# A change to a kernel

A Trainium2 kernel in raw Bass. Each change is traced through the code before it is run; then its result is given, and at the end why.

## The inputs

From the reference program:

~~~python
D_MODEL = 1024
BATCH = 1
SEQ = 512
DEPTH = 1
N_META = 16
SSM_WIDTH = 1024
SSM_GROUP = 16
SSM_GROUPS = SSM_WIDTH // SSM_GROUP
SSM_STATE = 64
DT_MIN = 1e-3
DT_MAX = 1e-1
HGRN_WIDTH = 1024
HGRN_HEAD_DIM = 128
HGRN_HEADS = HGRN_WIDTH // HGRN_HEAD_DIM
HGRN_CHUNK = 16
D_FF = 2816
CONV_WIDTH = 3
EPS = 1e-6
IN_COLS = SSM_WIDTH + 4 * HGRN_WIDTH + 2 * D_MODEL
GRID_W = 64
N_MEM = 256
HEAD_DIM = 64
NA_HEADS = 6
NA_WIDTH = NA_HEADS * HEAD_DIM
NA_WIN_ROWS = 8
NA_WIN_COLS = 16
RW_HEADS = 6
RW_WIDTH = RW_HEADS * HEAD_DIM
DECAY_LORA = 64
AAA_LORA = 64
GATE_LORA = 128
MEM_HEADS = 4
MEM_WIDTH = MEM_HEADS * HEAD_DIM
N_BRANCH = 3
N_EXPERTS = 16
EC_CAPACITY = 2
EXPERT_FF = 2 * D_MODEL
RMS_EPS = 1e-6
GN_EPS = 64e-5
IN_WIDTHS = (NA_WIDTH, NA_WIDTH, NA_WIDTH, RW_WIDTH, RW_WIDTH, RW_WIDTH, DECAY_LORA, AAA_LORA, GATE_LORA, MEM_WIDTH, D_MODEL, D_MODEL, D_MODEL)
D_IN = sum(IN_WIDTHS)
_drawn_inputs = setup_inputs
def setup_inputs(seed=0):
    out = dict(first_inputs(seed))
    for name, value in second_inputs(seed + 1).items():
        if name != "x":
            out[name + "_2"] = value
    return out
def setup_inputs(seed=0):
    import zlib
    import numpy as np
    out = dict(_drawn_inputs(seed))
    spreads = {}
    factors = {'ssm_lambda_re': 64.0,
     'ssm_b_re': 3.042,
     'ssm_b_im': 3.367,
     'ssm_c_re': 3.165,
     'ssm_c_im': 3.294,
     'hgrn_norm_g': 4.797,
     'ffn_norm_g': 2.764,
     'conv_b': 4.631,
     'norm_mix_g_2': 3.333,
     'norm_mem_g_2': 8.0,
     'na_rpb_2': 32.689,
     'rw_mu_w_2': 25.702,
     'rw_w2_2': 2.913,
     'rw_a0_2': 3.421,
     'rw_k_k_2': 55.52,
     'rw_k_a_2': 5.349,
     'rw_ln_g_2': 44.136,
     'rw_ln_b_2': 58.128,
     'norm_ffn_g_2': 11.905,
     'norm_final_g_2': 7.766}
    for name, (base, spread) in spreads.items():
        noise = np.random.default_rng([zlib.crc32(name.encode()), seed]).standard_normal(out[name].shape)
        drawn = base * np.exp(spread * noise) if base else spread * noise
        out[name] = jnp.asarray(drawn.astype(out[name].dtype))
    for name, factor in factors.items():
        out[name] = (out[name] * factor).astype(out[name].dtype)
    return out
~~~

## The kernel

This version passes the check below. Parts that the changes do not touch are left out, as marked.

~~~python
from contextlib import ExitStack
import itertools
import numpy as np
import concourse.bass as bass
from concourse import mybir
P = 128
ALU = mybir.AluOpType
ACT = mybir.ActivationFunctionType
F32 = mybir.dt.float32
X = mybir.AxisListType.X
D_MODEL = 1024
KT = D_MODEL // P
SEQ = 512
N_META = 16
LEN = SEQ + N_META
# ... lines 16 to 19 left out
def opener(nc, ctx, stage):
    free = sorted(nc.free_semaphores)
    half = len(free) // 2
# ... lines 23 to 30 left out
    def sb(name, shape, dt=F32):
        return ctx.enter_context(nc.sbuf_tensor(f"{stage}_{name}", shape, dt))
    def ps(name, shape):
        return ctx.enter_context(nc.psum_tensor(f"{stage}_{name}", shape, F32))
# ... lines 35 to 40 left out
    nc.tensor.matmul(to, w_high, x_low, start=start, stop=False)
    nc.tensor.matmul(to, w_low, x_high, start=False, stop=False)
    return nc.tensor.matmul(to, w_high, x_high, start=False, stop=stop)
def project_chain(nc, stage, steps, out_dram, x_first, w, w_high, w_low, res, e, x_raw, x_high, x_low, gain, gain_dram, sq_sum, w_next, w_next_high, w_next_low,
# ... lines 45 to 55 left out
    with ExitStack() as ctx:
# ... lines 57 to 81 left out
        w_ready = sem("w_ready")
# ... lines 83 to 87 left out
        stored = sem("stored")
# ... lines 89 to 103 left out
        with nc.Block() as block:
# ... lines 105 to 166 left out
            def _(act):
# ... lines 168 to 181 left out
                for g, (n, j) in enumerate(slots):
                    s = g % 2
                    _, _, epilogue, _, goes_to = steps[n]
                    if g + 1 < len(slots):
                        split_w_high(g + 1)
                    if j == 1 and n + 1 < len(steps) and steps[n + 1][0] is not None:
# ... lines 188 to 204 left out
                    if goes_to == "out":
                        act.dma_start(out_dram.rearrange("(m p) t -> p m t", p=P)[:, tiles(j)],
                                      res[:, tiles(j)]).then_inc(stored, 16)
# ... lines 208 to 225 left out
                act.wait_ge(stored, 16 * per_step)
            @block.vector
            def _(dve):
                def split_w_low(g):
# ... lines 230 to 233 left out
                    nc.vector.tensor_tensor(w_low[:, g % 2, 0:kt], w[:, g % 2, 0:kt], w_high[:, g % 2, 0:kt].bitcast(F32),
                                            ALU.subtract).then_inc(w_ready, 1)
                def split_x_low(n, k):
                    dve.wait_ge(x_high_ready, x_before[n] + k + 1)
                    nc.vector.tensor_tensor(x_lows[n % 2][:, k], (x_raw if n >= 1 else x_first)[:, k], x_highs[n % 2][:, k].bitcast(F32),
                                            ALU.subtract).then_inc(x_ready, 1)
# ... lines 240 to 243 left out
                for g, (n, j) in enumerate(slots):
                    s = g % 2
                    _, _, epilogue, _, goes_to = steps[n]
# ... lines 247 to 249 left out
                    if j == 1 and n + 1 < len(steps) and steps[n + 1][0] is not None:
# ... lines 251 to 256 left out
                    if n >= 1 and steps[n - 1][4] == "x":
# ... lines 258 to 262 left out
                    elif epilogue == "gate_add":
                        nc.vector.tensor_tensor(flat(gate[:, s]), y_of(s), flat(gate[:, s]), ALU.mult).then_inc(gated, 1)
                        dve.wait_ge(gated, sum(steps[i][2] == "gate_add" for i, _ in slots[:g + 1]))
# ... lines 266 to 269 left out
                    if goes_to == "x":
                        dve.wait_ge(x_high_ready, x_before[n + 1] + nm * (j + 1))
                        nc.vector.tensor_tensor(x_lows[(n + 1) % 2][:, tiles(j)], to,
                                                x_highs[(n + 1) % 2][:, tiles(j)].bitcast(F32),
                                                ALU.subtract).then_inc(x_ready, nm)
                    if goes_to == "out":
                        for k in range(nm * j, nm * j + nm):
                            dve.wait_ge(next_high_ready, k + 1)
                            nc.vector.scalar_tensor_tensor(x_low[:, k], res[:, k], gain[:, k:k + 1], x_high[:, k].bitcast(F32),
                                                           ALU.mult, ALU.subtract).then_inc(next_ready, 1)
# ... lines 280 to 288 left out
                        if j in (1, 2):
                            dve.wait_ge(w_next_high_ready, j)
                            nc.vector.tensor_tensor(w_next_low[:, j - 1], w_next[:, j - 1], w_next_high[:, j - 1].bitcast(F32),
                                                    ALU.subtract).then_inc(w_next_ready, 1)
def conv_gated_ffn(nc, stage, x_dram, x_high, x_low, sq_sum, w, w_high, w_low, w_up_dram, conv_w_dram, conv_b_dram, w_down_dram,
# ... lines 294 to 303 left out
    with ExitStack() as ctx:
# ... lines 305 to 316 left out
        w_ready = sem("w_ready")
# ... lines 318 to 329 left out
        out_ready = sem("out_ready")
# ... lines 331 to 345 left out
        with nc.Block() as block:
            @block.sync
            def _(sp):
                sp.dma_start(gains[:], gains_dram).then_inc(gains_loaded, 16)
                for n in range(4, items + 2):
                    s = n % 2
                    if n < items:
                        sp.wait_ge(w_ready, n - 3)
# ... lines 354 to 361 left out
                    if n >= FT + 3 and (n - FT - 3) % 2 == 0:
# ... lines 363 to 365 left out
                        else:
                            sp.wait_ge(out_ready, m - 1)
                        sp.dma_start(res_of(m), x_dram[m * P:(m + 1) * P, first:]).then_inc(res_loaded[m % 2], 16)
                sp.wait_ge(w_ready, items - 3)
# ... lines 370 to 372 left out
            def _(pe):
                for t in range(1, FT):
                    s = t % 2
                    if t >= 2:
                        pe.wait_ge(w_ready, t - 1)
                        pe.wait_ge(y_ready, t - 1)
                    for g in range(2):
                        for h in range(halves):
                            for k in range(kt):
                                tokens = slice(h * hw, (h + 1) * hw)
                                done = three_passes(nc, prod[:, s, g, h, 0:hw], w_high[:, s, g, k], w_low[:, s, g, k],
                                                    x_high[:, k, tokens], x_low[:, k, tokens], k == 0, k == kt - 1)
                    done.then_inc(prod_ready, 1)
                for n in range(FT, items):
                    m, half = divmod(n - FT, 2)
                    pe.wait_ge(w_ready, n - 1)
                    if half == 0:
                        if m < 2:
                            pe.wait_ge(y_ready, FT - 1 + m)
                        else:
                            pe.wait_ge(out_ready, m - 1)
                    high, low = piece_of(w_high, n % 2), piece_of(w_low, n % 2)
# ... lines 395 to 403 left out
            def _(act):
# ... lines 405 to 435 left out
                for m in range(kt):
                    if m < kt - 1:
                        split_w_high(FT + 2 * m + 2)
                    if m >= 1:
                        act.wait_ge(out_ready, m)
# ... lines 441 to 449 left out
            def _(dve):
                nc.vector.memset(y[:], 0.0).then_inc(consts_ready, 1)
                dve.wait_ge(consts_ready, 1)
                def split_w_low(n):
# ... lines 454 to 457 left out
                    if n < FT:
                        nc.vector.tensor_tensor(w_low[:, s], w[:, s], w_high[:, s].bitcast(F32), ALU.subtract).then_inc(w_ready, 1)
                    else:
                        nc.vector.tensor_tensor(piece_of(w_low, s), piece_of(w, s), piece_of(w_high, s).bitcast(F32),
                                                ALU.subtract).then_inc(w_ready, 1)
                def split_hidden_low(t):
                    dve.wait_ge(a_high_ready, t + 1)
                    nc.vector.tensor_tensor(a_low[:, t], hidden[:, t % 2], a_high[:, t].bitcast(F32), ALU.subtract).then_inc(a_ready, 1)
# ... lines 466 to 498 left out
                for m in range(kt):
                    if m < kt - 1:
                        split_w_low(FT + 2 * m + 2)
                    if m >= 1:
                        dve.wait_ge(next_high_ready, m)
                        nc.vector.scalar_tensor_tensor(next_low[:, m - 1], h[:, m - 1], gain_both[:, m - 1:m],
                                                       next_high[:, m - 1].bitcast(F32), ALU.mult, ALU.subtract).then_inc(next_low_ready, 1)
                    if m < kt - 1:
                        split_w_low(FT + 2 * m + 3)
                    else:
                        for n in range(2):
                            dve.wait_ge(first_high_ready, n + 1)
                            nc.vector.tensor_tensor(first_low[:, n], first_w[:, n], first_high[:, n].bitcast(F32),
                                                    ALU.subtract).then_inc(first_low_ready, 1)
                    dve.wait_ge(prod_ready, FT + 2 * m + 1)
                    dve.wait_ge(res_loaded[m % 2], 16 * (m // 2 + 1))
                    nc.vector.tensor_tensor(h[:, m], prod[:, m % 2, 0, 0, 0:TO], res_of(m), ALU.add).then_inc(out_ready, 1)
# ... lines 516 to 530 left out
GATE_TILES = 2 * D_MODEL // P
HALF_PAIRS = PAIRS // 2
COLS = CHUNKS
def in_and_s5_weights(nc, stage, x_dram, gain_dram, w_dram, lam_dram, b_dram, c_dram, d_dram, eye_dram, ident_dram, ident,
# ... lines 535 to 537 left out
    with ExitStack() as ctx:
# ... lines 539 to 543 left out
        w_high = sb("w_high", [P, 2, KT, P], F32R)
        w_low = sb("w_low", [P, 2, KT, P], F32R)
# ... lines 546 to 549 left out
        part, turned_in, scanned, state = chain_parts(-(-nc.sbuf_base // 32) * 32)
# ... lines 551 to 566 left out
        w_ready = sem("w_ready")
# ... lines 568 to 574 left out
        out_ready = sem("out_ready")
        stored = [sem(f"stored{s}") for s in range(2)]
# ... lines 577 to 608 left out
        with nc.Block() as block:
            @block.sync
            def _(sp):
                sp.dma_start(gain[:], gain_dram).then_inc(gain_loaded, 16)
                for n in range(IN_TILES):
                    if n >= 2:
                        sp.wait_ge(w_ready, n - 1)
# ... lines 616 to 621 left out
                    if S5_SLOT_U <= n < S5_SLOT_U + CHUNK:
                        j = n - S5_SLOT_U
                        for s in range(2):
                            sp.wait_ge(stored[s], 16)
# ... lines 626 to 640 left out
            def _(pe):
                def products(n):
                    s = n % 2
                    pe.wait_ge(w_ready, n + 1)
                    if n == 3:
                        pe.wait_ge(scale_log, 1)
                    elif n in (4, 5):
                        pe.wait_ge(out_ready, n - 3)
                    elif n >= 6:
                        pe.wait_ge(out_ready, n - 1)
                    for h in range(2):
                        tokens = slice(h * half_t, (h + 1) * half_t)
                        for k in range(KT):
                            if n == 0 and h == 0:
                                pe.wait_ge(x_ready, k + 1)
                            done = three_passes(nc, bank[:, banks_of(n) + h, 0:half_t], w_high[:, s, k], w_low[:, s, k],
# ... lines 657 to 718 left out
            def _(act):
# ... lines 720 to 733 left out
                def store(n):
                    act.wait_ge(out_ready, n + 1)
                    to = u_dram[n * P:(n + 1) * P, :] if n < KT else p_dram[(n - KT) * P:(n - KT + 1) * P, :]
                    act.dma_start(to, out[:, n % 2]).then_inc(stored[n % 2], 16)
# ... lines 738 to 784 left out
                for s in range(2):
                    act.wait_ge(stored[s], 16 * (IN_TILES // 2 - s))
            @block.vector
            def _(dve):
# ... lines 789 to 795 left out
                def mul_complex(o_re, o_im, x_re, x_im, w_re, w_im, w1, w2):
# ... lines 797 to 802 left out
                    nc.vector.tensor_tensor(o_re, o_re, w1, ALU.subtract).then_inc(setup, 1)
# ... lines 804 to 806 left out
                def times_in_place(re, im, w_re, w_im, w1, w2):
# ... lines 808 to 815 left out
                    nc.vector.tensor_tensor(re, re, w1, ALU.subtract).then_inc(setup, 1)
# ... lines 817 to 831 left out
                def coefficients():
# ... lines 833 to 850 left out
                    tt(co_im, co_im, t0, ALU.subtract)
                    tt(co_im, co_im, den, ALU.mult)
                    step(nc.vector.tensor_scalar(neg_im, a_im, -1.0, None, ALU.mult))
                def next_power(after, before, w_re, w_im, hf):
# ... lines 855 to 860 left out
                    nc.vector.tensor_tensor(after[:, RE], after[:, RE], tmp[:, IM], ALU.subtract).then_inc(setup, 1)
# ... lines 862 to 910 left out
                def split_w_low(n):
# ... lines 912 to 914 left out
                    nc.vector.tensor_tensor(w_low[:, n % 2], w[:, n % 2], w_high[:, n % 2].bitcast(F32),
                                            ALU.subtract).then_inc(w_ready, 1)
                def finish(n):
                    s = n % 2
                    dve.wait_ge(y_ready, n + 1)
                    if 2 <= n < IN_TILES - 1:
                        dve.wait_ge(stored[s], 16 * (n // 2))
# ... lines 922 to 924 left out
                    if n < KT:
                        nc.vector.tensor_tensor(
                            out[:, s].rearrange("p (t h c) -> p h c t", t=CHUNK, h=2),
                            y.rearrange("p h (c t) -> p h c t", t=CHUNK),
                            scale[:].rearrange("p h (c t) -> p h c t", t=CHUNK), ALU.mult).then_inc(out_ready, 1)
                    else:
                        to = out[:, s] if n < IN_TILES - 1 else last_out[:]
                        nc.vector.tensor_tensor(to.rearrange("p (h t) -> p h t", h=2), y, scale[:],
                                                ALU.mult).then_inc(out_ready, 1)
# ... lines 934 to 940 left out
                def first_states(m):
# ... lines 942 to 951 left out
                    nc.vector.tensor_tensor(turned_in[:, IM], part[:, RE, IM], part[:, IM, RE], ALU.subtract).then_inc(setup, 1)
# ... lines 953 to 965 left out
                    nc.vector.tensor_tensor(state[:, m, RE, :, 1:COLS + 1], part[:, RE, RE], part[:, IM, IM],
                                            ALU.subtract).then_inc(setup, 1)
# ... lines 968 to 1011 left out
                for k in range(KT):
# ... lines 1013 to 1015 left out
                    nc.vector.scalar_tensor_tensor(x_low[:, k], x_raw[:, k], gain[:, k:k + 1], x_high[:, k].bitcast(F32),
                                                   ALU.mult, ALU.subtract).then_inc(x_ready, 1)
# ... lines 1018 to 1037 left out
def s5_tail(nc, stage, u_dram, first_u, ident, wbt, toep, ca, s_mag, table, out_dram, early_loads, gate_w, gate_w_high, gate_w_low,
            last_dram, last_out, part, turned_in, scanned, state):
    GROUPS = 8
    with ExitStack() as ctx:
# ... lines 1042 to 1059 left out
        stored = [sem(f"stored{s}") for s in range(2)]
# ... lines 1061 to 1068 left out
        with nc.Block() as block:
            @block.sync
            def _(sp):
# ... lines 1072 to 1076 left out
                for m in range(KT):
# ... lines 1078 to 1082 left out
                    sp.dma_start(out_dram[m * P:(m + 1) * P, :], o[:, m % 2]).then_inc(stored[m % 2], 16)
                for s in range(2):
                    sp.wait_ge(stored[s], 16 * KT // 2)
# ... lines 1086 to 1137 left out
            def _(act):
# ... lines 1139 to 1142 left out
                for m in range(KT):
# ... lines 1144 to 1154 left out
                    if m >= 2:
                        act.wait_ge(stored[m % 2], 16 * (m // 2))
# ... lines 1157 to 1163 left out
            def _(dve):
# ... lines 1165 to 1169 left out
                for m in range(2, KT):
# ... lines 1171 to 1183 left out
                    nc.vector.tensor_tensor(turned_in[:, IM], part[:, RE, IM], part[:, IM, RE], ALU.subtract).then_inc(
# ... lines 1185 to 1198 left out
                    nc.vector.tensor_tensor(state[:, m % 2, RE, :, 1:COLS + 1], part[:, RE, RE], part[:, IM, IM],
                                            ALU.subtract).then_inc(state_ready, 1)
                    nc.vector.tensor_tensor(state[:, m % 2, IM, :, 1:COLS + 1], part[:, RE, IM], part[:, IM, RE],
                                            ALU.add).then_inc(state_ready, 1)
                for n in range(2):
                    dve.wait_ge(gate_w_high_ready, n + 1)
                    nc.vector.tensor_tensor(gate_w_low[:, n], gate_w[:, n], gate_w_high[:, n].bitcast(F32),
                                            ALU.subtract).then_inc(gate_w_ready, 1)
HEADS = 8
HCHUNK = 16
HCHUNKS = LEN // HCHUNK
def hgrn2(nc, stage, p_dram, first_f, lb, gain_dram, ident_dram, mask_dram, out_dram, x_high, x_low, x_scale, w_dram, w, w_high, w_low,
          gates_dram, og, v, next_loads, next_w, next_w_high, next_w_low):
    SUPER = 2 * HCHUNK
    tiles = [P] * (LEN // P) + ([LEN % P] if LEN % P else [])
    nt = len(tiles)
# ... lines 1215 to 1217 left out
    GROUP = 2 * nt
    LATE = GROUP + 1
    units = [(h, i) for h in range(HEADS) for i in range(nt)]
    U = len(units)
    with ExitStack() as ctx:
        sb, ps, sem = opener(nc, ctx, stage)
        later_f = sb("f", [P, HEADS - 2, LEN])
# ... lines 1225 to 1228 left out
        q = sb("q", [P, HEADS, LEN])
        logs = sb("logs", [P, HEADS, LEN])
# ... lines 1231 to 1234 left out
        before = sb("before", [P, 2, HCHUNKS])
        decay = sb("decay", [P, 2, per_head])
        resets = sb("resets", [P, LEN])
        low = sb("low", [P, 2, HEADS])
# ... lines 1239 to 1245 left out
        o_tok = sb("o_tok", [P, LATE + 2, P])
        o_scaled = sb("o_scaled", [P, 2, P])
        squares = sb("squares", [P, P])
        total = sb("total", [P, U])
        inverse = sb("inverse", [P, U])
# ... lines 1251 to 1254 left out
        f_loaded = {h: sem(f"f_loaded{h}") for h in range(2, HEADS)}
        qv_loaded = [sem(f"qv_loaded{h}") for h in range(HEADS)]
# ... lines 1257 to 1287 left out
        out_ready = sem("out_ready")
        stored = sem("stored")
# ... lines 1290 to 1295 left out
        w_ready = sem("w_ready")
        gate_made = sem("gate_made")
        gate_scaled = sem("gate_scaled")
        gate_stored = [sem(f"gate_stored{s}") for s in range(2)]
        def kv_of(j):
            return (bank[:, 2, 2 * P:3 * P], bank[:, 1, P:2 * P], bank[:, 4, 0:P], bank[:, 5, 0:P])[j]
        half_t = KEPT // 2
# ... lines 1303 to 1312 stand in the diff
            return first_f[:, h] if h < 2 else later_f[:, h - 2]
        def rows(part, h):
            at = part * D_MODEL + h * P
            return p_dram[at:at + P, :]
        def span(i):
            return slice(i * P, i * P + tiles[i])
        def states_before(n):
            return sum(per_tile for _, i in units[:n] if i < nt - 1)
        def kvs_through(n):
            return sum(1 for _, i in units[:n + 1] if i < nt - 1)
        def by_chunk(a):
            return a.rearrange("p (c t) -> p c t", t=HCHUNK)
        with nc.Block() as block:
            @block.sync
            def _(sp):
                def load_w(g):
                    sp.dma_start(w[:, g % 2].rearrange("p k m -> p (k m)"), w_dram[g * P:(g + 1) * P, :]).then_inc(w_loaded[g % 2], 16)
                for h in range(HEADS):
# ... lines 1331 to 1337 left out
                    if h >= 1:
                        sp.dma_start(q[:, h - 1], rows(0, h - 1)).then_inc(qv_loaded[h - 1], 16)
                        sp.dma_start(v[:, h - 1], rows(2, h - 1)).then_inc(qv_loaded[h - 1], 16)
                sp.dma_start(q[:, HEADS - 1], rows(0, HEADS - 1)).then_inc(qv_loaded[HEADS - 1], 16)
                sp.dma_start(v[:, HEADS - 1], rows(2, HEADS - 1)).then_inc(qv_loaded[HEADS - 1], 16)
                for h in range(HEADS):
# ... lines 1344 to 1350 stand in the diff
                        sp.dma_start(gates_dram[(g - 3) * P:(g - 2) * P, :], gate[:, (g - 3) % 2]).then_inc(gate_stored[(g - 3) % 2], 16)
                sp.wait_ge(exps_ready, 3 * HEADS)
                sp.wait_ge(qk_ready, QK_PARTS * HEADS)
                for n, (dst, src) in enumerate(next_loads):
                    sp.dma_start(dst, src).then_inc(next_loaded if n else next_w_loaded, 16)
                for h in range(HEADS - 2):
                    sp.wait_ge(out_ready, nt * (h + 1))
                    sp.dma_start(out_dram[h * P:(h + 1) * P, :], og[:, h]).then_inc(stored, 16)
# ... lines 1359 to 1367 stand in the diff
                    sp.wait_ge(gate_stored[s], 16 * GATE_TILES // 2)
            @block.scalar
            def _(act):
                act.wait_ge(bound_diff, 1)
                nc.scalar.activation(low[:, 0], low[:, 1], ACT.Sigmoid).then_inc(bound_sig, 1)
                def sigmoid(h):
# ... lines 1374 to 1376 left out
                def output_gate(h):
                    act.wait_ge(og_loaded, 16 * HEADS)
                    nc.scalar.activation(og[:, h], og[:, h], ACT.Silu).then_inc(gate_ready, 1)
# ... lines 1380 to 1402 left out
                def take_output(n):
# ... lines 1404 to 1409 left out
                    if n >= LATE + 2:
                        act.wait_ge(o_scaled_ready, n - LATE - 1)
                    nc.scalar.copy(o_tok[0:m, n % (LATE + 2)], bank[0:m, 3, 0:P]).then_inc(o_ready, 1)
# ... lines 1413 to 1417 left out
                def scale(n):
# ... lines 1419 to 1423 left out
                    nc.scalar.activation(o_scaled[0:m, n % 2], o_tok[0:m, n % (LATE + 2)], ACT.Copy,
# ... lines 1425 to 1439 left out
                for n in range(U + LATE):
                    if n + 2 < U:
                        copy_turned(n + 2)
                    if n < U:
# ... lines 1444 to 1446 left out
                    if n == U + 4:
                        act.wait_ge(next_w_loaded, 16)
                        nc.scalar.copy(next_w_high, next_w).then_inc(next_w_high_ready, 1)
                    if GROUP <= n <= U and n % GROUP == 0:
                        roots(n // GROUP - 1)
                    if n >= LATE:
                        scale(n - LATE)
                    for half in range(halves_through(n - 1), halves_through(n)):
                        if half % 2 and half // 2 + 2 < GATE_TILES:
# ... lines 1456 to 1465 left out
                    if n < U:
                        h, i = units[n]
                        if i == 1 and 1 <= h < HEADS - 1:
                            exponentials(h + 1)
            @block.gpsimd
            def _(pool):
                def prepare(h):
# ... lines 1473 to 1476 left out
                    if h >= 2:
                        pool.wait_ge(turn_made, nt * (h - 1))
                        pool.wait_ge(scores_made, nt * (h - 1))
                        pool.wait_ge(o_made, nt * (h - 1))
# ... lines 1481 to 1494 left out
                for h in range(HEADS):
                    prepare(h)
            @block.vector
            def _(dve):
# ... lines 1499 to 1505 left out
                nc.vector.tensor_tensor(low[:, 1], lb[:, 0], lb[:, 1], ALU.subtract).then_inc(bound_diff, 1)
# ... lines 1507 to 1521 left out
                def rests(h):
# ... lines 1523 to 1530 left out
                    nc.vector.tensor_tensor(by_chunk(logs[:, h]), ends[:, s].unsqueeze(2).broadcast_to([P, HCHUNKS, HCHUNK]),
                                            by_chunk(cum[:, s]), ALU.subtract).then_inc(rest_ready, 1)
# ... lines 1533 to 1541 left out
                def masked_scores(n):
                    m = tiles[units[n][1]]
                    dve.wait_ge(scores_made, n + 1)
                    if n >= 2:
                        dve.wait_ge(o_made, n - 1)
                    nc.vector.tensor_tensor(scores[0:m, n % 2, 0:m], bank[0:m, 2, 0:m], mask[0:m, 0:m], ALU.mult).then_inc(
                        scores_ready, 1)
                def chain(n):
                    h, i = units[n]
                    if i == nt - 1:
# ... lines 1552 to 1570 left out
                    of = slice(GROUP * g, GROUP * (g + 1))
                    nc.vector.reciprocal(inverse[:, of], inverse[:, of]).then_inc(inverted, 1)
                def finish(n):
                    h, i = units[n]
                    m = tiles[i]
                    dve.wait_ge(back_made, n + 1)
# ... lines 1577 to 1587 stand in the diff
                        dve.wait_ge(gate_stored[g % 2], 16 * (g // 2))
                    nc.vector.tensor_tensor(gate[:, g % 2, h * half_t:(h + 1) * half_t], bank[:, 6 + h, 0:half_t], gate_scale[:, h],
                                            ALU.mult).then_inc(gate_scaled, 1)
                bounded(0)
                bounded(1)
                running_sums(0)
                scale_gate(0, 0)
                rests(0)
                running_sums(1)
                scale_gate(0, 1)
                rests(1)
                pair_decays(0)
# ... lines 1600 to 1617 stand in the diff
                        dve.wait_ge(next_w_high_ready, 1)
                        nc.vector.tensor_tensor(next_w_low, next_w, next_w_high.bitcast(F32), ALU.subtract).then_inc(
                            next_w_ready, 1)
                    if 1 <= n < 3:
                        for h in range(2 + 3 * (n - 1), 5 + 3 * (n - 1)):
                            bounded(h)
                    if n < U:
                        h, i = units[n]
                        if i == 0 and 1 <= h < HEADS - 1:
                            running_sums(h + 1)
                        if i == 1 and 1 <= h < HEADS - 1:
# ... lines 1629 to 1639 stand in the diff
                    h, i = units[n]
                    m = tiles[i]
                    pe.wait_ge(qk_ready, QK_PARTS * h + 1)
                    pe.wait_ge(qv_loaded[h], 32)
                    if n >= 1:
                        pe.wait_ge(turn_ready, n)
# ... lines 1646 to 1658 left out
                def key_values(n):
# ... lines 1660 to 1662 left out
                    if i == nt - 1:
                        return
                    pe.wait_ge(scores_ready, n + 1)
                    pe.wait_ge(out_ready, max(0, n - LATE - 1))
# ... lines 1667 to 1691 left out
                def turn_back(n):
                    m = tiles[units[n][1]]
                    pe.wait_ge(o_scaled_ready, n + 1)
                    if n >= 1:
                        pe.wait_ge(out_ready, n)
                    nc.tensor.transpose(bank[:, 1, 0:m], o_scaled[0:m, n % 2], ident[0:m, 0:m]).then_inc(back_made, 1)
                def gate_products(first, last):
# ... lines 1699 to 1705 stand in the diff
                        done = three_passes(nc, bank[:, 6 + h, 0:half_t], w_high[:, g % 2, k], w_low[:, g % 2, k],
                                            x_high[:, k, tokens], x_low[:, k, tokens], k == 0, k == KT - 1)
                        if k == KT - 1:
                            done.then_inc(gate_made, 1)
                gate_products(0, first_groups)
                pe.wait_ge(params_loaded, 48)
# ... lines 1712 to 1716 left out
                for n in range(U + LATE + 1):
                    if n + 2 < U:
                        turn(n + 2)
                    gate_products(groups_through(n - 1), groups_through(n))
                    if n + 1 < U:
                        make_scores(n + 1)
                    if n >= LATE + 1:
                        turn_back(n - LATE - 1)
                    if n < U:
                        output(n)
                    if n + 1 < U:
# ... lines 1728 to 1746 left out
def attentions(nc, stage, na_q, na_k, na_v, first_bias, ident, mem_q_dram, mem_kv_dram, bias_dram, y_rw, w_dram, x_high, x_low, w, w_high, w_low):
# ... lines 1748 to 1752 left out
    U = len(pairs)
    NA_U = CT["na"] * QT
    v_tiles = [("na", t, j) for t in range(QT) for j in range(2)] + [("mem", 0, j) for j in range(2)]
    with ExitStack() as ctx:
# ... lines 1757 to 1765 left out
        low = sb("low", [P, U, 2])
        total = sb("total", [P, U, 2])
        inverse = sb("inverse", [P, U, 2])
# ... lines 1769 to 1801 left out
        with nc.Block() as block:
# ... lines 1803 to 1813 left out
            def _(pe):
# ... lines 1815 to 1874 left out
                for n in range(U):
                    if n + AHEAD < U:
                        scores(n + AHEAD)
                    if n + 1 < U:
# ... lines 1879 to 1881 left out
            def _(pool):
                for n in range(U):
# ... lines 1884 to 1888 left out
            def _(dve):
# ... lines 1890 to 1924 left out
                def split_rw_low(x):
                    dve.wait_ge(rw_high_ready, x + 1)
                    k = len(outs) + x
                    nc.vector.tensor_tensor(x_low[:, k], y_rw[:, x], x_high[:, k].bitcast(F32), ALU.subtract).then_inc(rw_low_ready, 1)
                def split_w_low():
                    dve.wait_ge(w_high_ready, 1)
                    nc.vector.tensor_tensor(w_low[:, 0], w[:, 0], w_high[:, 0].bitcast(F32), ALU.subtract).then_inc(w_low_ready, 1)
                def split_low(o):
                    kind, c = outs[o]
                    dve.wait_ge(x_high_ready, o + 1)
                    nc.vector.tensor_tensor(x_low[:, o], y[kind][:, c], x_high[:, o].bitcast(F32), ALU.subtract).then_inc(x_low_ready, 1)
                for n in range(U):
                    if n + AHEAD < U:
                        soften(n + AHEAD)
                    if n + AHEAD - 1 < U:
                        weigh(n + AHEAD - 1)
                    finish(n)
                    if n >= QT and n % QT == 2:
                        split_low(n // QT - 1)
# ... lines 1944 to 1947 left out
                split_low(len(outs) - 1)
            @block.scalar
            def _(act):
# ... lines 1951 to 1979 left out
                for n in range(U):
                    if n + AHEAD - 1 < U:
                        exponentials(n + AHEAD - 1)
                    if n + 1 < U:
# ... lines 1984 to 2032 left out
def front(nc, stage, h, gains, gain_both, gain_squared, first_high, first_low, w_dram, par_dram, mu_l_dram, lora_dram, ident_dram, x_high, x_low, scale, ident, raw, raw_l, out,
          ar, bh, kh, v, bonus, ends, lat_g, x_dram, p_dram, w, w_high, w_low, masks_dram, tri_dram, lowers, flats, sweep):
# ... lines 2035 to 2037 left out
    with ExitStack() as ctx:
# ... lines 2039 to 2071 left out
        w_ready = sem("w_ready")
# ... lines 2073 to 2079 left out
        out_ready = sem("out_ready")
        x_made = sem("x_made")
        x_stored = sem("x_stored")
        stored = [sem(f"stored{s}") for s in range(2)]
# ... lines 2084 to 2130 left out
        with nc.Block() as block:
            @block.sync
            def _(sp):
# ... lines 2134 to 2142 left out
                for n in range(2, tiles + 2):
                    if n >= 4:
                        sp.wait_ge(w_ready, n - 3)
# ... lines 2146 to 2186 left out
            def _(pe):
                def products(n):
                    s = n % 2
                    high, low = (first_high, first_low) if n < 2 else (w_high, w_low)
# ... lines 2191 to 2195 left out
                    if n >= 2:
                        pe.wait_ge(w_ready, n - 1)
                    if n >= 4:
                        pe.wait_ge(out_ready, n - 3)
# ... lines 2200 to 2265 left out
            def _(act):
# ... lines 2267 to 2284 left out
                def store(n):
                    m = n - RW_TILES
                    act.wait_ge(out_ready, n + 1)
                    act.dma_start(p_dram[m * P:(m + 1) * P, :], out[:, m % 2]).then_inc(stored[m % 2], 16)
                def prepare(d, i):
                    if i == 0:
# ... lines 2291 to 2295 left out
                        act.wait_ge(out_ready, FRONT_K + RW_X)
# ... lines 2297 to 2318 left out
                    if i == 3:
                        act.wait_ge(out_ready, FRONT_R + RW_X)
# ... lines 2321 to 2323 left out
                        if d == 1:
                            act.wait_ge(out_ready, FRONT_GATE + 1)
# ... lines 2326 to 2341 left out
                    if i == 9:
                        act.wait_ge(out_ready, FRONT_V + RW_X)
# ... lines 2344 to 2372 left out
                for s in range(2):
                    act.wait_ge(stored[s], 16 * ((tiles - RW_TILES + 1 - s) // 2))
            @block.vector
            def _(dve):
# ... lines 2377 to 2381 left out
                def split_x_low(k):
                    dve.wait_ge(x_high_ready, 1)
                    nc.vector.scalar_tensor_tensor(x_low[:, k], h[:, k], gain_both[:, k:k + 1], x_high[:, k].bitcast(F32),
                                                   ALU.mult, ALU.subtract).then_inc(x_low_ready, 1)
                def split_w_low(n):
# ... lines 2387 to 2389 left out
                    nc.vector.tensor_tensor(w_low[:, n % 2], w[:, n % 2], w_high[:, n % 2].bitcast(F32),
                                            ALU.subtract).then_inc(w_ready, 1)
# ... lines 2392 to 2407 left out
                def finish(n):
# ... lines 2409 to 2422 left out
                    else:
                        m = n - RW_TILES
                        to = out[:, m % 2]
                        if m >= 2:
                            dve.wait_ge(stored[m % 2], 16 * (m // 2))
                    nc.vector.tensor_tensor(to, bank[:, n % 4], scale[:], ALU.mult).then_inc(out_ready, 1)
# ... lines 2429 to 2569 left out
def rwkv7(nc, stage, ar, bh, kh, v, bonus, ends, lat_g, ident, par_dram, g2_dram, masks_dram, eyes_dram, tri_dram, x_high, x_low, scale,
          w_dram, mem_dram, mem_gain_dram, p_dram, kv_dram, mem, mem_high, mem_low, na_loads, w, w_high, w_low, flat, sweep):
    T = SEQ
    TM = N_MEM
    groups = [(d, i) for d in range(2) for i in range(T // P)]
    G = len(groups)
    heads_all = 2 * RW_X
    kv_tiles = range(SIDE_FIRST, SIDE_FIRST + MEM_TILES)
    with ExitStack() as ctx:
# ... lines 2579 to 2616 left out
        w_ready = sem("w_ready")
        side_made = sem("side_made")
        out_ready = sem("out_ready")
        stored = [sem(f"stored{s}") for s in range(2)]
# ... lines 2621 to 2663 left out
        def tile_of(g):
            d, i = groups[g]
# ... lines 2666 to 2699 left out
        with nc.Block() as block:
            @block.sync
            def _(sp):
                def load_w(n):
                    if n > 2:
                        sp.wait_ge(w_ready, n - 2)
# ... lines 2706 to 2734 left out
            def _(act):
# ... lines 2736 to 2740 left out
                def store(n):
                    act.wait_ge(out_ready, n + 1)
                    to, made = stores_to(n)
                    act.dma_start(to, made).then_inc(stored[n % 2], 16)
# ... lines 2745 to 2836 left out
                for s in range(2):
                    act.wait_ge(stored[s], 16 * ((SIDE_TILES + 1 - s) // 2))
            @block.tensor
            def _(pe):
                def side(slot):
                    for q in range(SIDE_UPTO[slot], SIDE_UPTO[slot + 1]):
                        n, k = divmod(q, KT)
                        s = n % 2
                        if k == 0:
                            if n >= 1:
                                pe.wait_ge(w_ready, n)
                            if n >= 2:
                                pe.wait_ge(out_ready, n - 1)
# ... lines 2850 to 2852 left out
                        if n in kv_tiles:
                            done = three_passes(nc, bank[:, s, 0:TM], w_high[:, s, k], w_low[:, s, k], mem_high[:, k],
                                                mem_low[:, k], k == 0, k == KT - 1)
                        else:
                            done = three_passes(nc, bank[:, s], w_high[:, s, k], w_low[:, s, k], x_high[:, k], x_low[:, k],
# ... lines 2858 to 3019 left out
            def _(dve):
# ... lines 3021 to 3139 left out
                def rest(s, d):
# ... lines 3141 to 3185 left out
def merge_and_router(nc, stage, x_high, x_low, w, w_high, w_low, gate_dram, x_dram, w_dram, gain_dram, router_dram, constants,
# ... lines 3187 to 3192 left out
    with ExitStack() as ctx:
# ... lines 3194 to 3210 left out
        w_ready = sem("w_ready")
# ... lines 3212 to 3378 left out
def expert_ffn(nc, stage, acc, xg, router_parts, square_sums, select, ident, slots, gain, late_parts, first_down, gate_dram, up_dram,
# ... lines 3380 to 3390 left out
    GROUP = P // 4
    with ExitStack() as ctx:
# ... lines 3393 to 3454 left out
        stored = sem("stored")
# ... lines 3456 to 3864 left out
def two_blocks(nc, d, out_dram):
# ... lines 3866 to 3881 left out
    with ExitStack() as keep:
# ... lines 3883 to 3917 left out
        with nc.sbuf_tensor("hgrn_early", [P, early_place // 4 + 6 * D_MODEL + 2 * LEN + 2 * HEADS - nc.sbuf_base // 4], F32), \
                nc.sbuf_tensor("hgrn_og", [P, HEADS, LEN], F32) as og, \
                nc.sbuf_tensor("hgrn_v", [P, HEADS, LEN], F32) as v:
# ... lines 3921 to 3932 left out
    with ExitStack() as keep:
# ... lines 3934 to 3939 left out
        w_high = keep.enter_context(nc.sbuf_tensor("ffn_w_high", [P, 2, 2, KT, P], F32R))
        w_low = keep.enter_context(nc.sbuf_tensor("ffn_w_low", [P, 2, 2, KT, P], F32R))
# ... lines 3942 to 3945 left out
        with nc.sbuf_tensor("merge_e", [P, 2, 2, KEPT], F32) as merge_e, \
                nc.sbuf_tensor("merge_early", [P, merge_end // 4 - nc.sbuf_base // 4], F32):
# ... lines 3948 to 3966 left out
    with late, ExitStack() as keep:
        x_high, x_low = next_high, next_low
        keep.enter_context(nc.sbuf_tensor("front_x_room", [P, 2 * KT * SEQ + (x_place - nc.sbuf_base) // 4], F32))
# ... lines 3970 to 3983 left out
        with ExitStack() as recurrent:
            def kept(name, *shape, dt=F32):
                return recurrent.enter_context(nc.sbuf_tensor(f"rw_{name}", [P, *shape], dt))
# ... lines 3987 to 3997 left out
            w_low = kept("w_low", 2, KT, P, dt=F32R)
# ... lines 3999 to 4013 left out
        w_high = keep.enter_context(nc.sbuf_tensor("merge_2_w_high", [P, 2, KT, P], F32R))
        w_low = keep.enter_context(nc.sbuf_tensor("merge_2_w_low", [P, 2, KT, P], F32R))
        attentions(nc, "att", na_q, na_k, na_v, first_bias, ident, q_mem, kv, d["na_bias"], bonus, d["w_merge_2"], x_high, x_low, w, w_high, w_low)
        def kept_late(name, shape):
            return late.enter_context(nc.sbuf_tensor(name, shape, F32, side="right"))
# ... lines 4019 to 4026 left out
        late_parts = [kept_late("scatter", [P, 2, SEQ]), kept_late("hot_aff", [P, 2, SEQ // P, 2, CAPACITY]),
                      kept_late("ye", [P, 2, 512]),
                      late.enter_context(nc.sbuf_tensor("hot_odd", [P, SEQ // P, 4 * CAPACITY], mybir.dt.float32r, side="right"))]
# ... lines 4030 to 4117 left out
~~~

## The check

Each version is built for the chip and then run in the instruction-level simulator with its race detector on. The run must end, and the outputs must be finite and agree with the reference within bounds. A version can fail by a data race, a semaphore race, a deadlock, NaN or inf, wrong values, a read of memory that it has not written, or a refusal by the build. The simulator fills memory that was never written with NaN and refuses most reads of bytes that still belong to an earlier tile.

## Change 1, to the kernel above

~~~diff
--- before.py
+++ after.py
@@ -1303,10 +1303,11 @@
         gate_scale = x_scale[:].rearrange("p h t -> p (h t)")[:, SKIP:].rearrange("p (h t) -> p h t", h=2)
         groups = 2 * KT
         first_groups = 2 * groups
-        steps = U + LATE - 4
+        tail_groups = 3 * (LATE + 1)
+        unit_groups = GATE_TILES * groups - first_groups - tail_groups
         def groups_through(n):
-            rest = GATE_TILES * groups - first_groups
-            return first_groups + min(rest, max(0, n + 1) * rest // steps)
+            within = unit_groups * min(max(0, n + 1), U) // U
+            return first_groups + within + tail_groups * max(0, n + 1 - U) // (LATE + 1)
         def halves_through(n):
             return groups_through(n) // KT
         def f(h):
@@ -1344,7 +1345,7 @@
                     sp.dma_start(og[:, h], rows(3, h)).then_inc(og_loaded, 16)
                 for g in range(3, GATE_TILES):
                     if g >= 4:
-                        sp.wait_ge(w_ready, g - 3)
+                        sp.wait_ge(w_ready, 2 * (g - 3))
                     load_w(g)
                     if g >= 3:
                         sp.wait_ge(gate_scaled, 2 * (g - 2))
@@ -1359,9 +1360,10 @@
                 for g in range(GATE_TILES - 3, GATE_TILES):
                     sp.wait_ge(gate_scaled, 2 * (g + 1))
                     sp.dma_start(gates_dram[g * P:(g + 1) * P, :], gate[:, g % 2]).then_inc(gate_stored[g % 2], 16)
-                for h in range(HEADS - 2, HEADS):
-                    sp.wait_ge(out_ready, nt * (h + 1))
-                    sp.dma_start(out_dram[h * P:(h + 1) * P, :], og[:, h]).then_inc(stored, 16)
+                    if g != GATE_TILES - 2:
+                        h = HEADS - 2 if g == GATE_TILES - 3 else HEADS - 1
+                        sp.wait_ge(out_ready, nt * (h + 1))
+                        sp.dma_start(out_dram[h * P:(h + 1) * P, :], og[:, h]).then_inc(stored, 16)
                 sp.wait_ge(next_loaded, 16 * (len(next_loads) - 1))
                 sp.wait_ge(stored, 16 * HEADS)
                 for s in range(2):
@@ -1577,11 +1579,12 @@
                     dve.wait_ge(gate_ready, h + 1)
                     nc.vector.scalar_tensor_tensor(og[:, h, span(i)], bank[:, 1, 0:m], gain[:, 0:1], og[:, h, span(i)],
                                                    ALU.mult, ALU.mult).then_inc(out_ready, 1)
-                def split_low(g):
+                def split_low(g, half):
                     dve.wait_ge(w_high_ready, g - 1)
                     dve.wait_ge(gate_made, 2 * (g - 1))
-                    nc.vector.tensor_tensor(w_low[:, g % 2], w[:, g % 2], w_high[:, g % 2].bitcast(F32), ALU.subtract).then_inc(
-                        w_ready, 1)
+                    ks = slice(KT // 2 * half, KT // 2 * (half + 1))
+                    nc.vector.tensor_tensor(w_low[:, g % 2, ks], w[:, g % 2, ks], w_high[:, g % 2, ks].bitcast(F32),
+                                            ALU.subtract).then_inc(w_ready, 1)
                 def scale_gate(g, h):
                     dve.wait_ge(gate_made, 2 * g + h + 1)
                     if g >= 2 and h == 0:
@@ -1600,18 +1603,21 @@
                 pair_decays(1)
                 dve.wait_ge(params_loaded, 48)
                 scale_gate(1, 0)
-                split_low(2)
+                split_low(2, 0)
+                split_low(2, 1)
                 scale_gate(1, 1)
                 masked_scores(0)
                 for n in range(U + LATE + 1):
                     if n < U:
                         chain(n)
+                    for half in range(halves_through(n - 1), halves_through(n)):
+                        scale_gate(half // 2, half % 2)
+                    if n + 1 < U:
+                        masked_scores(n + 1)
                     if GROUP < n <= U + 1 and n % GROUP == 1:
                         inverses(n // GROUP - 1)
-                    if n + 1 < U:
-                        masked_scores(n + 1)
-                    if n == 2:
-                        split_low(3)
+                    if n in (1, 2):
+                        split_low(3, n - 1)
                     if n >= LATE + 1:
                         finish(n - LATE - 1)
                     if n == U + 5:
@@ -1629,11 +1635,10 @@
                             rests(h + 1)
                         if i == 2 and 1 <= h < HEADS - 1:
                             pair_decays(h + 1)
-                    for half in range(halves_through(n - 1), halves_through(n)):
-                        scale_gate(half // 2, half % 2)
-                    for half in range(halves_through(n - 3), halves_through(n - 2)):
-                        if half % 2 and half // 2 + 2 < GATE_TILES:
-                            split_low(half // 2 + 2)
+                    for part in range(2):
+                        for half in range(halves_through(n - 2 - part), halves_through(n - 1 - part)):
+                            if half % 2 and half // 2 + 2 < GATE_TILES:
+                                split_low(half // 2 + 2, part)
             @block.tensor
             def _(pe):
                 def turn(n):
@@ -1699,7 +1704,7 @@
                     for at in range(first, last):
                         g, h, k = at // groups, at // KT % 2, at % KT
                         if at % groups == 0 and g >= 2:
-                            pe.wait_ge(w_ready, g - 1)
+                            pe.wait_ge(w_ready, 2 * (g - 1))
                         if k == 0 and g >= 1:
                             pe.wait_ge(gate_scaled, 2 * g + h - 1)
                         tokens = slice(SKIP + h * half_t, SKIP + (h + 1) * half_t)
~~~

### Trace

1. Hunks in order.
 - Schedule: `steps` is removed. `tail_groups`, `unit_groups` and a new `groups_through` pace the gate products of `hgrn2` (banks 6 and 7).
 - SP: `load_w(g)` waits for `2 * (g - 3)` on `w_ready`.
 - SP tail: the stores of `og` heads 6 and 7 move into the loop of the last gate stores.
 - DVE: `split_low` takes a `half` and writes four of the eight k slices of `w_low`, with one increment each.
 - DVE before the loop: `split_low(2, 0)` and `split_low(2, 1)`.
 - DVE loop: `scale_gate` moves ahead of `masked_scores`, `inverses` moves behind it, and `split_low(3, ...)` runs at n = 1 and 2.
 - DVE loop end: the splits run one and two steps after the halves they follow.
 - PE: the wait becomes `2 * (g - 1)`.

2. Constants. LEN = 528, so nt = 5, U = 40, GROUP = 10, LATE = 11. GATE_TILES = 16, `groups` = 16, total 256, `first_groups` = 32, `tail_groups` = 36, `unit_groups` = 188. `groups_through(-1)` = 32. At n = 0 it is 36, at n = 2 it is 46, at n = 3 it is 50, at n = 39 it is 220. It then grows by 3 a step: 223 at 40, 226 at 41, 253 at 50, 256 at 51. The PE and DVE loops run n = 0..51, so all 256 groups and all 32 halves are covered. Negative arguments clamp to 32, so nothing repeats halves 0..3, which `scale_gate` handles before the loop.

3. Does ACT, whose loop stops at n = 50, still split every high part? The last needed half is 27 (g = 15), complete at 224 groups, which is n = 41. Yes.

4. `w_ready` counts. Before the loop it reaches 2, and n = 1 and n = 2 make it 4. Half 5 completes at n = 3, so `split_low(4, 0)` runs at n = 4 and part 1 at n = 5. PE asks for 2(g-1), exactly both parts of tiles 2..g. Could part 0 of a tile overtake part 1 of the one before? Odd halves are 16 groups apart and a step adds at most 5, so they are at least three steps apart. The last, g = 15, lands at n = 42 and 43.

5. Buffer reuse. `split_low(g, half)` waits `gate_made >= 2 * (g - 1)`, meaning both halves of g-2 are multiplied before either piece of slot g % 2 is overwritten. `ks` gives 0:4 and 4:8, together the full KT. For `load_w(g)`, 2(g-3) is both parts of tiles 2..g-2, so the earlier `w` slot has been read by DVE. DVE in turn waited for `w_high_ready`. At g = 4 the wait is 2, met before the loop. The operands keep their dtype and partitions; only the k range shrinks.

6. Can PE enter tile g before DVE can supply it? If half 2(g-2)+1 completes in step m, `groups_through(m)` is at most 16(g-1)+4. Entering g needs 16g+1, at least 13 more, hence step m+3 or later. DVE issues part 1 in step m+2. Its preceding instructions there need scores, gate halves and `back_made` from PE steps up to m+2. Tile 3 is entered in PE step 3, and its second part is issued in DVE step 2. No cycle.

7. Gate banks. PE starts (g, h) after `gate_scaled >= 2 * g + h - 1`, the count including (g-1, h). Starting half j+2 needs at least 5 groups beyond the step that completed j, so it falls in a later step. DVE step s depends only on PE step s or earlier.

8. The moved `scale_gate` sits before `masked_scores(n + 1)`. PE step n runs `turn(n + 2)`, then the gate products, then `make_scores(n + 1)`, so the gate half is ready first. The preceding key-values step needs `masked_scores(n)` from DVE step n-1 and `out_ready` n-12, also from step n-1. Closed.

9. `inverses` behind `masked_scores`: at step 11 ACT's `scale(0)` may need it. `masked_scores(12)` needs 13 `scores_made` from PE step 11 and `o_made` 11 from PE step 10. `copy_turned(12)` is in ACT step 10, and `copy_turned(13)` precedes `scale` in step 11. `roots(0)` is in ACT step 10. On the printed lines, nothing before `inverses(0)` needs `scale(0)`.

10. Gate output slots. `scale_gate(g, 0)` waits for `16 * (g // 2)`. For g = 14 (n = 43) that needs store 12, which SP issues at loop g = 15 after `w_ready` 24 and `gate_scaled` 26, both reached by n = 37. For g = 15 (n = 49) store 13 is needed, behind `out_ready` 30. `finish(29)` gives that at n = 41, and `gate_scaled` 28 also comes at n = 41. Store 13 is issued before the new `out_ready` 35 wait, so that wait cannot block it.

11. SP tail: g = 13 adds head 6, g = 14 adds none, g = 15 adds head 7. With six earlier heads that is 8 stores, matching `16 * HEADS`. Each head store keeps its `nt * (h + 1)` wait. The closing gate waits of 128 match eight stores per slot.

12. `split_low(3, 0)` at n = 1 needs `w_high_ready` 2, and `bounded(2..4)` follows it on DVE. Where ACT splits high tile 3, and whether logs waiting on those bounded heads precede it, is in left-out lines. A hold-up could arise there, but no printed line shows one.

13. Next-stage weights: ACT copies at n = 44 and DVE subtracts at n = 45, while gate products now last to 51 instead of 46. They overlapped before as well, and the addresses are left out. SP issues the loads after the same kind of waits as before.

14. Forecast: a pass. The riskiest new access is the half-tile write of `w_low`, closed by `dve.wait_ge(gate_made, 2 * (g - 1))` on the write side and `pe.wait_ge(w_ready, 2 * (g - 1))` on the read side. The remaining doubt is a deadlock around tile 3's earlier split.

Verdict before the run: it passes the check (chance of passing: 86 in 100).

### Result

The version passed the check. It also gave the right result on a Trainium2 chip.

## Why change 1 passed

A near version deadlocked:

~~~text
DeadlockException: Deadlock detected!
simulate(): machine quiescent with 5 timeline(s) still parked — deadlock:
  Core 0: DVE waits for PE, PE waits for DVE.
  Core 0: DVE is stuck at I-5181 (EventSemaphore, just before kernel.py:1549): hgrn_scores_made (Sem134) is 4 and must be >= 5. PE I-6208 (Matmult, kernel.py:1661) would add 1, but comes 9 instructions after I-6197, where PE is stuck; 35 more instructions would add to it.
[cut]
~~~

From that version to this one:

~~~diff
--- before.py
+++ after.py
@@ -1617,6 +1617,6 @@
                     if GROUP < n <= U + 1 and n % GROUP == 1:
                         inverses(n // GROUP - 1)
-                    if n in (2, 3):
-                        split_low(3, n - 2)
+                    if n in (1, 2):
+                        split_low(3, n - 1)
                     if n >= LATE + 1:
                         finish(n - LATE - 1)
~~~

A tight place is the first entry to gate tile 3. `groups_through(2)` is 32 + 14 = 46 and `groups_through(3)` is 32 + 18 = 50, so PE reaches group 48 in its step 3. There it runs `pe.wait_ge(w_ready, 2 * (g - 1))`, a wait for 4, ahead of `make_scores(4)`. The two tile-2 increments come before the loop. `if n in (1, 2): split_low(3, n - 1)` adds the other two by DVE step 2, whose `masked_scores(3)` needs `make_scores(3)` from PE step 2 and `o_made` 2 from PE step 1. So the count is 4 before DVE can block on `masked_scores(4)`.

The near version used `if n in (2, 3)` with `split_low(3, n - 2)`. Its second half came in DVE step 3, behind `masked_scores(4)`, which waits for `scores_made` 5. The message shows exactly that: `hgrn_scores_made` is 4 and must be >= 5, and the PE Matmult that would add 1 (I-6208) lies behind I-6197, where PE is stuck. The message does not name PE's semaphore; by the code it is likely `w_ready`, at 3 of 4. The rule comes from the code and the message: two in-order streams must not each put the wait ahead of the increment the other needs.

Later tiles keep the margin: part 1 runs two steps after its half, while PE enters the tile at least three steps after it.

The trace in hindsight. Step 6 decided it: "Tile 3 is entered in PE step 3, and its second part is issued in DVE step 2." The near run confirms that a half issued in DVE step 3 hangs. The recounts hold: 46 and 50 groups, 4 on `w_ready`, last splits at n = 42 and 43, 8 head stores. The pass settles step 12's doubt about ACT's order before `split_low(3, 0)` at n = 1, and step 13's about next-stage weights, for the simulator; the chip run separately gave the right result. Steps 8, 9, 12 and 13 rested partly on left-out lines: where `key_values` is called, the wait in `roots`, ACT's tile-3 split, and buffer addresses.

To carry over. When a change re-paces work interleaved on two in-order engine streams, compute the step in which the consumer first waits, and check that the producer issues its last needed increment before any wait of its own on something the consumer issues after that point. Check the hand-placed first trips separately from the formula-driven ones.
